# A change to a kernel

A Trainium2 kernel in raw Bass. Each change is traced through the code before it is run; then its result is given, and at the end why.

## The inputs

From the reference program:

~~~python
D_MODEL = 1024
BATCH = 1
SEQ = 512
DEPTH = 2
N_GROUPS = 4
GROUP_WIDTH = D_MODEL // N_GROUPS
D_MIX = N_GROUPS * GROUP_WIDTH
CONV_KERNEL = 31
MLA_HEADS = 4
MLA_NOPE = 64
MLA_ROPE = 32
MLA_V = GROUP_WIDTH // MLA_HEADS
MLA_Q_RANK = 192
MLA_KV_RANK = 128
DIFF_HEADS = 4
DIFF_HALF = GROUP_WIDTH // DIFF_HEADS // 2
DIFF_V = 2 * DIFF_HALF
POOL_WINDOWS = (2, 4, 8, 16)
POOL_GROUPS = len(POOL_WINDOWS)
POOL_CH = GROUP_WIDTH // POOL_GROUPS
REL_BUCKETS = 32
REL_MAX_DIST = 128
MEM_LEN = 256
XA_HEADS = 4
XA_HEAD_DIM = D_MODEL // XA_HEADS
D_FF = 2816
FFN_CONV = 3
QBLK = 128
ROPE_BASE = 10000.0
NEG_INF = -1e30
IN_SIZES = (2 * GROUP_WIDTH,
            MLA_Q_RANK, MLA_KV_RANK, MLA_ROPE,
            GROUP_WIDTH, GROUP_WIDTH, GROUP_WIDTH,
            GROUP_WIDTH)
D_IN = sum(IN_SIZES)
IN_SPLITS = tuple(int(s) for s in np.cumsum(IN_SIZES)[:-1])
kernel_name = 'hybrid_parallel_head_group_block'
~~~

The reference program's inputs, by name, type and shape:

~~~text
x: float32 [1, 512, 1024]
mem: float32 [1, 256, 1024]
positions: int32 [512]
rel_bias: float32 [32, 4]
norm_mix: float32 [2, 1024]
w_in: float32 [2, 1024, 1888]
w_out: float32 [2, 1024, 1024]
conv_dw: float32 [2, 31, 256]
conv_dw_b: float32 [2, 256]
conv_ln_g: float32 [2, 256]
conv_ln_b: float32 [2, 256]
conv_pw: float32 [2, 256, 256]
conv_pw_b: float32 [2, 256]
mla_q_norm: float32 [2, 192]
mla_w_uq: float32 [2, 192, 384]
mla_kv_norm: float32 [2, 128]
mla_w_ukv: float32 [2, 128, 512]
diff_lq1: float32 [2, 32]
diff_lk1: float32 [2, 32]
diff_lq2: float32 [2, 32]
diff_lk2: float32 [2, 32]
diff_subln: float32 [2, 64]
pool_w: float32 [2, 4, 64, 64]
pool_scale: float32 [2, 256]
norm_xa: float32 [2, 1024]
mem_norm: float32 [2, 1024]
xa_wq: float32 [2, 1024, 1024]
xa_wk: float32 [2, 1024, 1024]
xa_wv: float32 [2, 1024, 1024]
xa_wo: float32 [2, 1024, 1024]
norm_ffn: float32 [2, 1024]
ffn_up: float32 [2, 1024, 5632]
ffn_dw: float32 [2, 3, 5632]
ffn_dw_b: float32 [2, 5632]
ffn_down: float32 [2, 2816, 1024]
norm_final: float32 [1024]
~~~

## The kernel

This version passes the check below. Parts that the changes do not touch are left out, as marked.

~~~python
from contextlib import ExitStack
import math
import numpy as np
import concourse.bass as bass
from concourse import mybir
F32 = mybir.dt.float32
F32R = mybir.dt.float32r
BF16 = mybir.dt.bfloat16
I32 = mybir.dt.int32
ACT = mybir.ActivationFunctionType
ALU = mybir.AluOpType
AX = mybir.AxisListType
P = 128
D = 1024
S = 512
# ... lines 16 to 31 left out
N_IN, N_WK, N_WV, N_OUT, N_WQ, N_WO, N_UP = 0, 15, 23, 31, 39, 47, 55
# ... lines 33 to 36 left out
N_LAST = N_UP + GROUPS * N_GROUP
N_END = N_LAST + 2 * REST + KT
GROUP_TILES = [GROUP] * GROUPS + [REST]
VCOLS = {}
_n = 0
for _name, _w in (("g_next", 8), ("conv_b", 2), ("ln_g", 2), ("ln_b", 2), ("pw_b", 2), ("qn", 2),
                  ("kvn", 1), ("subln", 1), ("li", 1), ("one_li", 1), ("pscale", 2), ("g_xa", 8),
                  ("g_mem", 8), ("g_ffn", 8), ("dw", 2 * TAPS), ("lam", 4 * 32), ("ffn", 8 * FT)):
    VCOLS[_name] = _n
    _n += _w
NV = _n
CCOLS = {}
_n = 0
for _name, _w in (("ident", P), ("ones", P), ("bones", P), ("pair", P), ("invf", 1), ("phase", 1),
                  ("phase_rad", 1), ("sign", 1), ("tb", 1), ("invw", 2), ("inv16", 32), ("eps6", 1),
                  ("eps5", 1), ("rel", 4), ("relprev", 4),
                  ("keep", 1), ("ahead", 1), ("turn", 1), ("rel0", 1), ("g0", 8)):
    CCOLS[_name] = _n
    _n += _w
NCC = _n
SW_UQ0, SW_UQ1, SW_K, SW_V, SW_PW, SW_POOL, NSW = 0, 512, 1024, 1280, 1536, 2048, 2304
# ... lines 58 to 76 stand in the diff
    V_BEFORE[_name] = _same[-1] if _same else None
V_FREED = {owner: [n for n, o in V_USES if o == owner] for owner in ("dve", "act", "root")}
ROOTS = V_FREED["root"]
PAIR_ENDS = ("mla0", "mla1", "diff0", "diff1")
# ... lines 81 to 87 stand in the diff
STEPS = 38
def pair_step(n):
    return 2 * n + 5 + int(n % 4 == 0)
def tile_at(u):
    return 2 * (u // 8) + u % 2, u // 2 % 4, u % 2
PAIR_AT = {pair_step(n): n for n in range(16)}
class Steps:
    def __init__(self, eng, sem):
        self.eng, self.sem, self.base, self.n = eng, sem, 0, 0
    def __call__(self, ins):
        self.n += 1
        ins.then_inc(self.sem, 1)
        self.eng.wait_ge(self.sem, self.base + self.n)
    def enter(self, base):
        self.saved, self.base, self.n = self.n, base, 0
    def leave(self, per, times):
        assert self.n == per, (self.n, per)
        self.n, self.base = self.saved + per * times, 0
def block_program(nc, xT, memT, pos, const, vecs, small, w_first, w_main, w_up, w_down, w_last, out):
    with ExitStack() as ctx:
        sem_list = []
# ... lines 109 to 128 left out
        b_hi, bh_at = sb("b_hi", [P, KT, S], F32R)
        b_lo, bl_at = sb("b_lo", [P, KT, S], F32R)
# ... lines 131 to 200 left out
        psum = ctx.enter_context(nc.psum_tensor("psum", [P, 8, 512], F32))
# ... lines 202 to 214 left out
        v_full, v_dve, v_act = sem("v_full"), sem("v_freed_by_dve"), sem("v_freed_by_act")
# ... lines 216 to 218 left out
        root, root_inv = sem("root_of_stat"), sem("root_inverted")
# ... lines 220 to 230 left out
        ud_done = sem("pool_differences")
        y_hi, y_lo = sem("y_hi"), sem("y_lo")
# ... lines 233 to 252 left out
        with nc.Block() as block:
# ... lines 254 to 278 left out
            def _(act):
# ... lines 280 to 306 left out
                act.activation(mroot[:], SC[0][:, 0:M], ACT.Sqrt, bias=c("eps6"), scale=1.0 / D).then_inc(root, 1)
                evicts(4, 6)
                act.wait_ge(angles, 1)
                act.activation(rope[64:P, :], rtmp[64:P, :], ACT.Sin).then_inc(root, 1)
                evicts(6, 8)
            @block.gpsimd
            def _(pool):
# ... lines 314 to 339 left out
                step(pool.tensor_scalar(turns, turns, magic, None, ALU.subtract))
# ... lines 341 to 354 left out
                pool.wait_ge(root, 2)
                pool.tensor_scalar(rope[rows, :], rope[rows, :], col("sign"), None, ALU.mult).then_inc(pads, 1)
            @block.vector
            def _(dve):
# ... lines 359 to 362 left out
                step(dve.tensor_tensor(delta[:], c("rel", 0, 4), c("relprev", 0, 4), ALU.subtract))
# ... lines 364 to 373 left out
                step(dve.tensor_scalar(posf[:, S:S + P], posf[:, S:S + P], c("turn"), c("tb"), ALU.mult, ALU.subtract))
                dve.wait_ge(tab_hi, 1)
                dve.tensor_tensor(ll[:], lf[:], lh[:].bitcast(F32), ALU.subtract).then_inc(tab_lo, 1)
# ... lines 377 to 386 left out
                def lower_x(k):
                    dve.wait_ge(x_hi, k + 1)
                    at = bass.ds(k, 1)
                    dve.scalar_tensor_tensor(a_lo[:, at, :], x_sb[:, at, :], cst[:, bass.ds(k + CCOLS["g0"], 1)],
                                             a_hi[:, at, :].bitcast(F32), ALU.mult, ALU.subtract).then_inc(x_lo, 1)
# ... lines 392 to 401 left out
                dve.wait_ge(root, 1)
# ... lines 403 to 429 left out
        with nc.Fori(0, L) as layer:
            with nc.Block() as block:
                def loads(n, b):
                    return (n - b) * 8
                def g_free(eng, n, owner):
                    if owner == "act":
                        eng.wait_ge(g_act, n - 2 - N_WK + 1)
                    else:
                        eng.wait_ge(g_dve, g_dve_count(n - 2, owner))
                def g_dve_count(n, phase):
                    return n + 1 if phase == "in" else n + 1 - (N_OUT - N_WK)
                @block.sync
                def _(sp):
# ... lines 443 to 454 left out
                    for n in range(4, N_WK):
                        load(n, n % 2, w_main[layer, IN_ORDER[n]])
                    loads_of(N_WK, 10, w_main, src_base=N_WK)
                    def load_bias(u):
                        if u in (0, 1):
                            sp.wait_ge(acc_done, 2)
                        elif u == 2:
                            sp.wait_ge(v_full, V_AT["stat_kv"] + 1)
                        elif u == 3:
                            sp.wait_ge(g_dve, N_WK)
# ... lines 465 to 468 left out
                    for n in range(25, 35):
                        load(n, n % 2, w_main[layer, n])
                        for u in BIAS_AFTER.get(n, ()):
# ... lines 472 to 485 left out
                def _(pool):
# ... lines 487 to 490 left out
                    def window_sums(i):
                        pool.wait_ge(g_dve, 8 + i)
                        u = ud[:, i, :]
                        step(pool.tensor_tensor(psa[:, 0:526], u[:, 1:527], u[:, 0:526], ALU.add))
                        if i == 0:
                            step(pool.tensor_tensor(psb[64:P, 0:524], psa[64:P, 2:526], psa[64:P, 0:524], ALU.add))
                        else:
                            step(pool.tensor_tensor(psb[:, 0:524], psa[:, 2:526], psa[:, 0:524], ALU.add))
                            step(pool.tensor_tensor(psa[:, 0:520], psb[:, 4:524], psb[:, 0:520], ALU.add))
                            step(pool.tensor_tensor(psb[64:P, 0:512], psa[64:P, 8:520], psa[64:P, 0:512], ALU.add))
                    def window_differences(i):
                        u = ud[:, i, :]
                        if i == 0:
                            wins = ((slice(0, 64), psa, 14), (slice(64, P), psb, 12))
                        else:
                            wins = ((slice(0, 64), psa, 8), (slice(64, P), psb, 0))
                        for rows, win, o in wins:
                            inv16 = cst[rows, CCOLS["inv16"] + 16 * i:CCOLS["inv16"] + 16 * i + 16]
                            invw = cst[rows, CCOLS["invw"] + i:CCOLS["invw"] + i + 1]
                            pool.tensor_tensor(win[rows, o:o + 16], win[rows, o:o + 16], inv16, ALU.mult)
                            step(pool.tensor_scalar(win[rows, o + 16:o + S], win[rows, o + 16:o + S], invw, None,
                                                    ALU.mult))
                            pool.tensor_tensor(u[rows, PPAD:PPAD + S], win[rows, o:o + S], u[rows, PPAD:PPAD + S],
                                               ALU.subtract).then_inc(ud_done, 1)
                        pool.wait_ge(ud_done, 2 * i + 2)
                    def upper(n):
                        pool.wait_ge(w_load[n % 2], loads(n, n % 2))
                        pool.wait_ge(g_full, n - 1)
                        pool.wait_ge(w_hi, n)
                        pool.tensor_copy(wh[:, n % 2].rearrange("p k m -> p (k m)"), raw[:, n % 2, :]).then_inc(w_hi, 1)
                    def lower(n):
                        pool.wait_ge(w_hi, n + 1)
                        pool.wait_ge(w_lo, n)
                        pool.tensor_tensor(wl[:, n % 2].rearrange("p k m -> p (k m)"), raw[:, n % 2, :],
                                           wh[:, n % 2].rearrange("p k m -> p (k m)").bitcast(F32),
                                           ALU.subtract).then_inc(w_lo, 1)
                    def sum_squares(norm):
                        for k in range(KT):
                            n = norm * KT + k
                            pool.wait_ge(sq_in, n + 1)
                            if k == 0:
                                pool.tensor_copy(ssum[:], sqx[:, 0, :]).then_inc(ss_in, 1)
# ... lines 533 to 546 stand in the diff
                    sum_squares(1)
                    sum_squares(2)
                @block.scalar
                def _(act):
                    def hi(n, b=None, width=KT * P):
                        b = n % 2 if b is None else b
                        if not isinstance(n, int) or n >= 2:
                            act.wait_ge(w_load[b], loads(n, b))
                            act.wait_ge(g_full, n - 1)
                        act.activation(wh[:, b].rearrange("p k m -> p (k m)")[:, 0:width], raw[:, b, 0:width],
                                       ACT.Copy).then_inc(w_hi, 1)
                    def v_wait(name):
                        act.wait_ge(v_full, V_AT[name] + 1)
                        return V[V_BANK[name]]
                    def roots(name, eps, scale, cols=4):
                        act.activation(thin[:, ROOTS.index(name), 0:cols], v_wait(name)[:, 0:cols], ACT.Sqrt, bias=eps,
                                       scale=scale).then_inc(root, 1)
                    def row_of(name):
                        act.activation(rbc[:], v_wait(f"{name}_row"), ACT.Copy).then_inc(v_act, 1)
                    def split_x(i, norm, gain):
                        n = norm * KT + i
# ... lines 568 to 593 left out
                    ps = v_wait("kr")
                    act.activation(km[64:P, :, :], ps[64:P, :].rearrange("p (o s) -> p o s", o=1)
                                   .broadcast_to([64, 4, S]), ACT.Copy).then_inc(v_act, 1)
                    for h in range(4):
                        act.activation(km[0:64, h, :], v_wait(f"kn{h}")[0:64, :], ACT.Copy).then_inc(v_act, 1)
                    for i in range(2):
                        act.activation(vm[:, 2 * i:2 * i + 2, :], v_wait(f"vm{i}").rearrange("p (t f) -> p t f", t=2),
# ... lines 601 to 606 left out
                    def pair_used(n):
                        if n % 4 < 3:
                            act.wait_ge(pv_done, 3 * (n // 4) + n % 4 + 1)
                        else:
                            act.wait_ge(v_full, V_AT[PAIR_ENDS[n // 4]] + 1)
# ... lines 612 to 616 left out
                        act.wait_ge(t_full, u + 1)
                        if u >= 4:
                            pair_used(u // 2 - 2)
                        act.activation(ptr[:, u % 4], TR[u % 2].rearrange("p (k q) -> p k q", k=4),
                                       ACT.Copy).then_inc(t_free, 1)
                    for t in range(STEPS):
                        if t < 16:
                            exp_map(t)
                        elif t < 32:
                            exp_map(2 * t - 16)
                            exp_map(2 * t - 15)
                        if 1 <= t < 17:
                            scale_rows(t - 1)
                        if TURN_LAG <= t < 32 + TURN_LAG:
                            evict_pt(t - TURN_LAG)
                        if t == 2:
                            act.wait_ge(memf_in, 16)
                            for k in range(KT):
                                if k < KT - 1:
                                    act.wait_ge(a_used, k + 1)
                                else:
# ... lines 638 to 649 stand in the diff
                        if t == 10:
                            act.wait_ge(lam_in, 2)
                            act.activation(lam[:, 2:4], lam[:, 0:2], ACT.Exp).then_inc(lam_e, 1)
# ... lines 653 to 672 stand in the diff
                            i = t // 8 - 3
                            act.activation(sqx[:, 0, :], v_wait(f"diff{i}"), ACT.Square).then_inc(sub_sq, 1)
                            if i == 1:
                                act.wait_ge(y_lo, 1)
                            act.activation(sqx[:, 1, :], V[V_BANK[f"diff{i}"]], ACT.Copy).then_inc(v_act, 1)
                        if t in VX_AT:
                            g = VX_AT[t]
                            act.activation(vx[:, :, GW * g:GW * g + GW],
                                           v_wait(f"vx{g}").rearrange("p (m f) -> p m f", m=2), ACT.Copy).then_inc(v_act, 1)
                        if t in (29, 37):
                            i = t // 37
                            roots(f"sub{i}", c("eps5"), 1.0 / 64, 8)
                        if t in (32, 37):
                            i = int(t == 37)
                            act.wait_ge(v_dve, V_FREED["dve"].index(f"sub{i}_row") + 1)
                            act.activation(b_hi[:, 4 + i, :], sqx[:, 1, :], ACT.Copy).then_inc(y_hi, 1)
                        n = CHUNK_AT.get(t)
                        if n is not None and n + 2 not in POOL_HI:
# ... lines 691 to 698 stand in the diff
                            act.activation(kx[:, n - N_WK, :] if i < 0 else vxt[:, i % 2, :], G[n % 2][:, 0:M],
                                           ACT.Copy).then_inc(g_act, 1)
                    act.wait_ge(w_hi, N_OUT + 2)
                    for i in range(KT):
                        n = N_OUT + i
                        hi(n + 2)
                        act.wait_ge(g_dve, g_dve_count(n, "out"))
                        split_x(i, 0, v("g_xa", i))
                    hi(N_WQ + 2)
                    roots("stat_xa", c("eps6"), 1.0 / D)
                    row_of("stat_xa")
                    for n in range(N_WQ + 1, N_WO):
                        hi(n + 2)
                    for t in range(11):
                        if t < 8:
                            act.wait_ge(xmax, t + 1)
                            act.wait_ge(t_full, 32 + t - 3 if t >= 4 else 32)
                            for q in range(2):
                                k = 2 * t + q
                                act.activation(ering[:, t % 4, M * q:M * q + M], SC[t % 2][:, M * q:M * q + M], ACT.Exp,
                                               bias=xneg[:, k:k + 1], accum_out=sums[:, 48 + k:49 + k]).then_inc(e_done, 1)
                        if 2 <= t < 10:
                            u = t - 2
                            act.wait_ge(t_full, 32 + u + 1)
                            act.wait_ge(v_full, V_AT[("diff1", "diff1", "xo1", "xo3")[u // 2]] + 1)
                            act.activation(pt[u // 2 % 2][:, 0:2, M * (u % 2):M * (u % 2) + M],
                                           TR[u % 2].rearrange("p (k q) -> p k q", k=2), ACT.Copy).then_inc(t_free, 1)
                        if t >= 4 and t % 2 == 0:
                            for i in range(t - 4, t - 2):
                                act.activation(b_hi[:, i, :], v_wait(f"xo{i}"), ACT.Copy).then_inc(o_hi, 1)
# ... lines 729 to 733 left out
                    def out_hi(jj, f):
                        act.wait_ge(act_in, f + 1)
                        act.activation(b_hi[:, bass.ds(jj, 1), :], prod[:].rearrange("p (o s) -> p o s", o=1),
# ... lines 737 to 771 left out
                def _(dve):
                    step = Steps(dve, dve_steps)
                    def lo(n, b=None):
                        b = n % 2 if b is None else b
                        dve.wait_ge(w_hi, n + 1)
                        dve.tensor_tensor(wl[:, b].rearrange("p k m -> p (k m)"), raw[:, b, :],
                                          wh[:, b].rearrange("p k m -> p (k m)").bitcast(F32),
                                          ALU.subtract).then_inc(w_lo, 1)
                    def v_wait(name):
                        dve.wait_ge(v_full, V_AT[name] + 1)
                        return V[V_BANK[name]]
                    def own_v(name):
                        dve.wait_ge(v_dve, V_FREED["dve"].index(name) + 1)
                    def inverse(name, cols=4):
                        r = ROOTS.index(name)
                        dve.wait_ge(root, r + 1)
# ... lines 788 to 794 left out
                    lo(0)
                    lo(1)
# ... lines 797 to 801 left out
                    def convolve(count):
                        for _ in range(min(count, len(taps))):
                            i, j = taps.pop(0)
                            win, w = conv_in[:, i, j:j + S], v("dw", TAPS * i + j)
                            if j == 0:
                                step(dve.tensor_scalar(acc[:, i, :], win, w, v("conv_b", i), ALU.mult, ALU.add))
                            else:
                                ins = dve.scalar_tensor_tensor(acc[:, i, :], win, w, acc[:, i, :], ALU.mult, ALU.add)
                                if j < TAPS - 1:
                                    step(ins)
                                else:
                                    ins.then_inc(acc_done, 1)
                    def latents():
                        row = v_wait("stat_q_row")
                        for i, rows in enumerate((slice(0, P), slice(0, 64))):
                            g = vec[rows, VCOLS["qn"] + i:VCOLS["qn"] + i + 1]
                            ins = dve.scalar_tensor_tensor(cq[rows, i, :], cq[rows, i, :], g, row[rows, :],
                                                           ALU.mult, ALU.mult)
                            ins.then_inc(qkv_n if i == 0 else v_dve, 1)
                        dve.scalar_tensor_tensor(ckv[:], ckv[:], v("kvn"), v_wait("stat_kv_row"), ALU.mult,
                                                 ALU.mult).then_inc(v_dve, 1)
                        dve.tensor_tensor(cq[64:P, 1, :], cq[64:P, 1, :], rope[64:P, :], ALU.mult).then_inc(kr_in, 1)
                    for n in range(12):
                        if n == 0:
# ... lines 826 to 831 stand in the diff
                            dve.wait_ge(g_dve, n + 1)
                            dve.tensor_tensor(places[n], places[n], sqx[:, i, :], ALU.mult).then_inc(glu_done, 1)
                            dve.wait_ge(glu_done, i + 1)
                        if n == 2:
                            dve.wait_ge(pads, 2)
                            for i in range(2):
                                step(dve.tensor_tensor(lqk[:, i, :], v("lam", 64 * i, 32), v("lam", 64 * i + 32, 32),
                                                       ALU.mult))
                                dve.tensor_reduce(lam[:, i:i + 1], lqk[:, i, :], AX.X, ALU.add).then_inc(lam_in, 1)
                            step(dve.tensor_tensor(lam[:, 5:6], v("subln"), v("one_li"), ALU.mult))
                        if n == 8:
                            inverse("stat_q")
                            inverse("stat_kv")
# ... lines 845 to 854 stand in the diff
                                                 mins[:, m:m + 1]).then_inc(s_seen, 1)
                    for t in range(STEPS + 1):
                        if t < 16:
                            if t >= RING:
                                dve.wait_ge(t_full, t - RING + 1)
                            negatives(t, ering[:, t % RING, :], mask[:, tile_at(t)[1], :], C_MLA)
                        elif t < 32:
                            u = t - 16
                            dve.wait_ge(bias_in[u % 4], u // 4 * 16 + 16)
                            if u >= 4:
                                dve.wait_ge(t_full, 16 + u - 4 + 1)
                            for m in range(2):
                                k = 2 * u + m
                                negatives(16 + k, dring[:, k % 8, :], bias[u % 4], C_DIFF)
                        if 1 <= t < 17:
                            m = t - 1
                            dve.wait_ge(e_done, m + 1)
                            dve.reciprocal(rec[:, m:m + 1], sums[:, m:m + 1]).then_inc(rec_in, 1)
                        elif 17 <= t < 33:
                            u, k = t - 17, 2 * t - 18
                            e0, e1 = dring[:, 2 * u % 8, :], dring[:, (2 * u + 1) % 8, :]
                            dve.wait_ge(e_done, k + 2)
                            dve.reciprocal(rec[:, k:k + 2], sums[:, k:k + 2]).then_inc(rec_in, 1)
                            dve.wait_ge(rec_in, 16 + u + 1)
# ... lines 879 to 898 stand in the diff
                                dve.scalar_tensor_tensor(acc[:, i, :], ps, -1.0 / GW, acc[:, i, :],
                                                         ALU.mult, ALU.add).then_inc(cent if i == 0 else v_dve, 1)
                            own_v("ln_mean")
                        if t in (13, 21):
                            i = t // 8 - 1
                            dve.wait_ge(y_hi, Y_AT[f"mla{i}"])
                            dve.tensor_tensor(b_lo[:, 2 + i, :], v_wait(f"mla{i}"), b_hi[:, 2 + i, :].bitcast(F32),
                                              ALU.subtract).then_inc(v_dve, 1)
                        if t == 14:
# ... lines 908 to 921 stand in the diff
                        if t in (30, 37):
                            inverse(f"sub{t // 37}", 8)
                        if t in (31, 37):
                            i = t // 37
                            row = v_wait(f"sub{i}_row")
                            dve.wait_ge(v_act, V_FREED["act"].index(f"diff{i}") + 1)
                            dve.scalar_tensor_tensor(sqx[:, 1, :], sqx[:, 1, :], lam[:, 5:6], row,
                                                     ALU.mult, ALU.mult).then_inc(v_dve, 1)
                        if t in (33, 38):
                            i = t // 38
                            dve.wait_ge(y_hi, Y_AT[f"diff{i}"])
                            dve.tensor_tensor(b_lo[:, 4 + i, :], sqx[:, 1, :], b_hi[:, 4 + i, :].bitcast(F32),
                                              ALU.subtract).then_inc(y_lo, 1)
# ... lines 935 to 940 stand in the diff
                        b = n % 2 if b is None else b
                        dve.wait_ge(g_full, n + 1)
                        at = bass.ds(i, 1)
                        dve.tensor_tensor(x_sb[:, at, :], x_sb[:, at, :], G[b].rearrange("p (o s) -> p o s", o=1),
                                          ALU.add).then_inc(g_dve, 1)
                    def split_x(i, norm, gain):
                        dve.wait_ge(x_hi, norm * KT + i + 1)
                        dve.scalar_tensor_tensor(a_lo[:, i, :], x_sb[:, i, :], gain, a_hi[:, i, :].bitcast(F32),
                                                 ALU.mult, ALU.subtract).then_inc(x_lo, 1)
                    for i in range(KT):
                        residual(i, N_OUT + i)
                        lo(N_OUT + i + 2)
                        split_x(i, 0, v("g_xa", i))
                    for i in range(KT):
                        n = N_WQ + i
                        lo(n + 2)
                        if i == 0:
                            inverse("stat_xa")
                            row_in("stat_xa")
                        dve.wait_ge(g_full, n + 1)
                        dve.scalar_tensor_tensor(qx[:, i, :], G[n % 2], C_XA, rbc[:], ALU.mult, ALU.mult).then_inc(g_dve, 1)
                    for t in range(11):
# ... lines 963 to 973 left out
                        if t >= 4 and t % 2 == 0:
                            for i in range(t - 4, t - 2):
                                dve.wait_ge(o_hi, i + 1)
                                dve.tensor_tensor(b_lo[:, i, :], v_wait(f"xo{i}"), b_hi[:, i, :].bitcast(F32),
                                                  ALU.subtract).then_inc(v_dve, 1)
                    for i in range(KT):
                        residual(i, N_WO + i)
                        lo(N_WO + i + 2)
                        split_x(i, 1, v("g_ffn", i))
                    def out_lo(jj, f):
                        dve.wait_ge(act_hi, f + 1)
                        at = bass.ds(jj, 1)
                        dve.tensor_tensor(b_lo[:, at, :], prod[:].rearrange("p (o s) -> p o s", o=1),
                                          b_hi[:, at, :].bitcast(F32), ALU.subtract).then_inc(act_lo, 1)
                    def up_pair(n, jj, f, first=False, tail=True):
                        step(dve.tensor_copy(fvec[:], vec[:, bass.ds(f * 8 + VCOLS["ffn"], 8)]))
                        for s in range(2):
# ... lines 991 to 995 left out
                            lo(n + s + 2, (N_UP + s) % 2)
# ... lines 997 to 1007 left out
                    for g in range(GROUPS + 1):
# ... lines 1009 to 1016 left out
                        if g < GROUPS:
                            n = base + 2 * tiles
                            for s in range(2):
                                residual(s, n + s)
                                lo(n + s + 2)
                            with dve.Fori(1, KT // 2) as j:
                                for s in range(2):
                                    residual(j * 2 + s, j * 2 + n + s, (N_UP + s) % 2)
                                    lo(j * 2 + n + s + 2, (N_UP + s) % 2)
                    for i in range(KT):
                        n = N_END - KT + i
                        residual(i, n)
                        if i < KT - 2:
                            lo(n + 2)
                        split_x(i, 2, v("g_next", i))
                @block.tensor
                def _(pe):
# ... lines 1034 to 1060 left out
                    def bank(name, first=True):
                        if first and V_BEFORE[name]:
                            before, owner = V_USES[V_AT[V_BEFORE[name]]]
                            freed = {"dve": v_dve, "act": v_act, "root": root}[owner]
# ... lines 1065 to 1107 left out
                    pe.wait_ge(v_dve, V_FREED["dve"].index("stat_q_row") + 1)
# ... lines 1109 to 1111 left out
                    pe.wait_ge(v_dve, V_FREED["dve"].index("stat_kv_row") + 1)
# ... lines 1113 to 1121 left out
                    def bank_seen(m):
                        if m >= 2:
                            pe.wait_ge(s_seen, m - 1)
# ... lines 1125 to 1140 left out
                            for place in range(2):
                                h = 2 * (n // 4 % 2) + place
                                last = pe.matmul(ps[64 * place:64 * place + 64, qb * P:qb * P + P],
                                                 vals[:, kb, 64 * h:64 * h + 64],
                                                 ptr[:, 2 * (n % 2) + place, kb, :], start=(kb == 0), stop=(kb == 3))
                        last.then_inc(pv_done if qb < 3 else v_full, 1)
                    def y_ready(k):
                        name = Y_ORDER[k]
                        if name.startswith("diff"):
                            pe.wait_ge(y_lo, Y_AT[name] - 6)
                        else:
                            pe.wait_ge(v_dve, V_FREED["dve"].index(name) + 1)
                    pe.wait_ge(v_act, V_FREED["act"].index("kn3") + 1)
                    pe.wait_ge(v_dve, V_FREED["dve"].index("uq3") + 1)
                    for t in range(STEPS):
                        if t < 16:
                            h, qb, _ = tile_at(t)
                            bank_seen(t)
                            pe.matmul(SC[t % 2], qm(h)[:, qb * P:qb * P + P], km[:, h, :], start=True,
                                      stop=True).then_inc(s_full, 1)
                        elif t < 32:
# ... lines 1162 to 1192 stand in the diff
                            pe.wait_ge(g_act, 8 + 2 * g + 2)
                            ps = bank(f"vx{g}")
                            for m in range(2):
                                for k in range(2):
# ... lines 1197 to 1204 stand in the diff
                        if t in (29, 37):
                            i = t // 37
                            pe.wait_ge(sub_sq, i + 1)
                            sums_of(f"sub{i}", (sqx[:, 0, :], c("bones", 0, P)[:, 0:P:64]))
                        if t == 31:
                            row_of("sub0", 2)
                        if t in PAIR_AT:
                            weighted_pair(PAIR_AT[t])
                        n = CHUNK_AT.get(t)
                        if n is not None:
                            if n < N_WK:
                                gemm(n, n % 2, a_hi, a_lo, free="in", used=a_used if n == N_WK - 1 else None)
                            else:
                                gemm(n, n % 2, memh, meml, M, "in" if n < N_WK + 2 else "act",
                                     ready=(lambda i: pe.wait_ge(m_lo, i + 1)) if n == N_WK else None)
                        if t == 34:
                            gemm(N_OUT, 1, b_hi, b_lo, free="act", tiles=Y_TILES[0:3], ready=y_ready, end=False)
                        if t == 35:
                            gemm(N_OUT, 1, b_hi, b_lo, tiles=Y_TILES[3:6], ready=y_ready, begin=False, end=False)
                        if t == 36:
                            gemm(N_OUT, 1, b_hi, b_lo, tiles=Y_TILES[6:7], ready=y_ready, begin=False, end=False)
                    gemm(N_OUT + 1, 0, b_hi, b_lo, free="act", tiles=Y_TILES[0:4], end=False)
                    row_of("sub1", 2)
                    gemm(N_OUT + 1, 0, b_hi, b_lo, tiles=Y_TILES[4:7], begin=False, end=False)
                    gemm(N_OUT, 1, b_hi, b_lo, tiles=Y_TILES[7:], ready=y_ready, begin=False)
                    gemm(N_OUT + 1, 0, b_hi, b_lo, tiles=Y_TILES[7:], begin=False)
                    gemms(N_OUT, KT, b_hi, b_lo, S, "out", lead=2)
# ... lines 1232 to 1269 left out
                    gemm(N_WO, 1, b_hi, b_lo, free="wo",
                         ready=lambda i: pe.wait_ge(v_dve, V_FREED["dve"].index(f"xo{i}") + 1))
                    gemm(N_WO + 1, 0, b_hi, b_lo, free="wo")
                    gemms(N_WO, KT, b_hi, b_lo, S, "wo", lead=2)
                    for g in range(GROUPS + 1):
# ... lines 1275 to 1283 left out
                        def down(s, part, begin=False, end=False):
                            gemm(n + s, 1 - s, b_hi, b_lo, free="down" if begin else None, tiles=part,
# ... lines 1286 to 1290 left out
                        gemms(base + 2 * tiles, KT, b_hi, b_lo, S, "down", tiles=range(tiles), lead=2)
            nc.all_engine_barrier(sems_to_clear=all_sems)
        with nc.Block() as block:
# ... lines 1294 to 1297 left out
            def _(act):
                act.wait_ge(v_full, 1)
                act.activation(rtmp[:], V[0], ACT.Sqrt, bias=c("eps6"), scale=1.0 / D).then_inc(root, 1)
            @block.vector
            def _(dve):
                dve.wait_ge(root, 1)
# ... lines 1304 to 1320 left out
def _layout(inputs):
    f = {k: np.asarray(a) for k, a in inputs.items()}
# ... lines 1323 to 1412 left out
def kernel(**inputs):
# ... lines 1414 to 1417 left out
    for name, a in _layout(inputs).items():
# ... lines 1419 to 1426 left out
~~~

## The check

Each version is built for the chip and then run in the instruction-level simulator with its race detector on. The run must end, and the outputs must be finite and agree with the reference within bounds. A version can fail by a data race, a semaphore race, a deadlock, NaN or inf, wrong values, a read of memory that it has not written, or a refusal by the build. The simulator fills memory that was never written with NaN and refuses most reads of bytes that still belong to an earlier tile. The race detector takes semaphore waits and drains, with what follows from them, as order. Queue order serves between TensorE's matmuls and transposes, except in the row-tile case below; on another engine it does not order a compute instruction's write after an earlier compute instruction's read, whatever the distance. It also counts as data races, when nothing orders them, two engines on one PSUM bank and 32-partition quadrant, reads included; two matmuls from different row tiles of one tiling mode into one bank and quadrant; and two Pool instructions in which different Q7 cores both read or both write the same 16 partitions, the cores being counted from each operand's start partition. A wait on an engine's compute instruction covers its earlier compute instructions. Most reads of SBUF or PSUM bytes last written under another tensor's name are refused, padding included.

## Change 1, to the kernel above

~~~diff
--- before.py
+++ after.py
@@ -58,19 +58,19 @@
 V_USES = ([("stat_mix", "root"), ("stat_mix_row", "act"), ("stat_q", "root"), ("stat_kv", "root"),
            ("stat_q_row", "dve"), ("stat_kv_row", "dve"), ("kr", "act"), ("uq0", "dve"),
            ("uq1", "dve"), ("uq2", "dve"), ("uq3", "dve")] + [(f"kn{h}", "act") for h in range(4)] +
-          [("vm0", "act"), ("vm1", "act"), ("ln_mean", "dve"), ("pool0", "dve"), ("ln_var", "root"),
-           ("ln_var_row", "dve"), ("pool1", "dve"), ("mla0", "dve"), ("vc0", "act"), ("vc1", "act"),
-           ("pw0", "dve"), ("pw1", "dve"), ("vx0", "act"), ("mla1", "dve"), ("vx1", "act"), ("diff0", "act"),
-           ("vx2", "act"), ("sub0", "root"), ("sub0_row", "dve"), ("diff1", "act"), ("vx3", "act"),
+          [("vm0", "act"), ("vm1", "act"), ("pool0", "dve"), ("pool1", "dve"), ("vc0", "act"), ("vc1", "act"),
+           ("mla0", "dve"), ("ln_mean", "dve"), ("ln_var", "root"), ("ln_var_row", "dve"), ("vx0", "act"),
+           ("mla1", "dve"), ("vx1", "act"), ("pw0", "dve"), ("pw1", "dve"), ("diff0", "act"), ("vx2", "act"),
+           ("sub0", "root"), ("sub0_row", "dve"), ("diff1", "act"), ("vx3", "act"),
            ("sub1", "root"), ("sub1_row", "dve"), ("stat_xa", "root"), ("stat_xa_row", "act")] +
           [(f"xo{i}", "dve") for i in range(8)] + [("stat_ffn", "root"), ("stat_ffn_row", "act")])
-Y_ORDER = {6: "pool0", 7: "pool1", 2: "mla0", 0: "pw0", 1: "pw1", 3: "mla1", 4: "diff0", 5: "diff1"}
+Y_ORDER = {6: "pool0", 7: "pool1", 2: "mla0", 3: "mla1", 0: "pw0", 1: "pw1", 4: "diff0", 5: "diff1"}
 Y_TILES = list(Y_ORDER)
 Y_AT = {name: i + 1 for i, name in enumerate(Y_ORDER.values())}
 V_AT = {name: i for i, (name, _) in enumerate(V_USES)}
 V_BANK = {name: i % 2 for name, i in V_AT.items()}
 V_BANK.update({name: int(name in ("mla0", "mla1", "diff0", "diff1"))
-               for name, i in V_AT.items() if V_AT["ln_mean"] <= i <= V_AT["sub1_row"]})
+               for name, i in V_AT.items() if V_AT["pool0"] <= i <= V_AT["sub1_row"]})
 V_BEFORE = {}
 for _name, _at in V_AT.items():
     _same = [b for b in V_AT if V_BANK[b] == V_BANK[_name] and V_AT[b] < _at]
@@ -81,7 +81,7 @@
 IN_ORDER = [0, 1, 2, 3, 4, 5, 6, 13, 14, 7, 8, 9, 10, 11, 12]
 CHUNK_AT = {t: 12 + i for i, t in enumerate((0, 1, 2, 3, 4, 5, 6, 7, 9, 11, 13, 15, 17, 19, 21, 23, 26, 29, 32))}
 VX_AT = {19: 0, 22: 1, 28: 2, 36: 3}
-POOL_LO = range(2, N_OUT + 2)
+POOL_LO = range(N_WK, N_OUT + 2)
 POOL_HI = range(25, N_OUT + 2)
 BIAS_AFTER = {25: (2, 3, 0, 1), 27: (4,), 28: (5, 6), 29: (7, 8), 30: (9, 10), 31: (11, 12, 13), 32: (14, 15)}
 TURN_LAG = 3
@@ -533,14 +533,13 @@
                             else:
                                 pool.wait_ge(ss_in, n)
                                 pool.tensor_tensor(ssum[:], ssum[:], sqx[:, k % 2, :], ALU.add).then_inc(ss_in, 1)
+                    for i in range(2):
+                        window_sums(i)
+                        window_differences(i)
                     for n in POOL_LO:
                         if n in POOL_HI:
                             upper(n)
                         lower(n)
-                        if n in (10, 12):
-                            window_sums(n // 2 - 5)
-                        if n in (11, 13):
-                            window_differences(n // 2 - 5)
                     sum_squares(0)
                     pool.wait_ge(g_full, N_WO + 1)
                     pool.memset(up[:, :, 0:2], 0.0).then_inc(up_pads, 1)
@@ -638,12 +637,12 @@
                                     act.wait_ge(g_full, N_WK)
                                 act.activation(memh[:, k, :], memf[:, k, :], ACT.Copy,
                                                scale=v("g_mem", k)).then_inc(m_hi, 1)
-                        if t in (5, 11):
-                            i = t // 11
+                        if t in (1, 3):
+                            i = t // 2
                             act.activation(b_hi[:, 6 + i, :], v_wait(f"pool{i}"), ACT.Copy,
                                            scale=v("pscale", i)).then_inc(y_hi, 1)
-                        if t in (13, 14):
-                            i = t - 13
+                        if t in (6, 8):
+                            i = t // 2 - 3
                             act.activation(vc[:, :, P * i:P * i + P],
                                            v_wait(f"vc{i}").rearrange("p (t f) -> p t f", t=4),
                                            ACT.Copy).then_inc(v_act, 1)
@@ -653,20 +652,20 @@
                         if t in (12, 20):
                             i = t // 8 - 1
                             act.activation(b_hi[:, 2 + i, :], v_wait(f"mla{i}"), ACT.Copy).then_inc(y_hi, 1)
-                        if t == 5:
+                        if t == 13:
                             act.wait_ge(v_dve, V_FREED["dve"].index("ln_mean") + 1)
                             for i in range(2):
                                 act.activation(sqx[:, i, :], acc[:, i, :], ACT.Square).then_inc(cent_sq, 1)
-                        if t == 7:
+                        if t == 15:
                             roots("ln_var", c("eps5"), 1.0 / GW)
-                        if t == 11:
+                        if t == 20:
                             act.wait_ge(cn, 1)
                             act.wait_ge(v_dve, V_FREED["dve"].index("ln_var_row") + 1)
                             for i in range(2):
                                 act.activation(sqx[:, i, :], sqx[:, i, :], ACT.Silu, bias=v("ln_b", i),
                                                scale=v("ln_g", i)).then_inc(silu, 1)
-                        if t in (15, 17):
-                            i = (t - 15) // 2
+                        if t in (23, 25):
+                            i = (t - 23) // 2
                             act.activation(b_hi[:, i, :], v_wait(f"pw{i}"), ACT.Identity,
                                            bias=v("pw_b", i)).then_inc(y_hi, 1)
                         if t in (28, 36):
@@ -691,8 +690,6 @@
                             hi(n + 2)
                         if n is not None and n >= N_WK:
                             act.wait_ge(g_full, n + 1)
-                            if n == N_WK + 4:
-                                act.wait_ge(ud_done, 4)
                             i = n - N_WV
                             if i >= 2:
                                 act.wait_ge(v_full, V_AT[f"vx{i // 2 - 1}"] + 1)
@@ -826,6 +823,7 @@
                             inverse("stat_mix")
                             row_in("stat_mix")
                         scaled(n, places[n])
+                        lo(n + 2)
                         if n in (1, 3):
                             i = n // 2
                             dve.wait_ge(gate_out, i + 1)
@@ -845,10 +843,10 @@
                         if n == 9:
                             latents()
                         if n >= 2:
-                            convolve({2: 3, 3: 3, 9: 2}.get(n, 5))
+                            convolve(3 if 4 <= n < 8 else 2 if n != 9 else 0)
                     for h in range(4):
                         dve.tensor_tensor(qm(h), v_wait(f"uq{h}"), rope[:], ALU.mult).then_inc(v_dve, 1)
-                        convolve(3)
+                        convolve(2)
                     def negatives(m, dst, add, scale):
                         dve.wait_ge(s_full, m + 1)
                         dve.tensor_tensor_reduce(dst, SC[m % 2], add, -scale, 3e38, ALU.add, ALU.min,
@@ -879,20 +877,20 @@
                             step(dve.tensor_scalar(e1, e1, rec[:, k + 1:k + 2], lam[:, 4:5], ALU.mult, ALU.mult))
                             dve.scalar_tensor_tensor(e0, e0, rec[:, k:k + 1], e1, ALU.mult,
                                                      ALU.add).then_inc(p_ready, 1)
-                        if t < 2:
-                            convolve(4)
+                        if t != 2:
+                            convolve(3)
                         if t == 2:
                             for k in range(KT):
                                 dve.wait_ge(m_hi, k + 1)
                                 dve.scalar_tensor_tensor(meml[:, k, :], memf[:, k, :], v("g_mem", k),
                                                          memh[:, k, :].bitcast(F32), ALU.mult,
                                                          ALU.subtract).then_inc(m_lo, 1)
-                        if t in (6, 12):
-                            i = t // 12
+                        if t in (2, 4):
+                            i = t // 2 - 1
                             dve.wait_ge(y_hi, Y_AT[f"pool{i}"])
                             dve.scalar_tensor_tensor(b_lo[:, 6 + i, :], v_wait(f"pool{i}"), v("pscale", i),
                                                      b_hi[:, 6 + i, :].bitcast(F32), ALU.mult, ALU.subtract).then_inc(v_dve, 1)
-                        if t == 4:
+                        if t == 13:
                             ps = v_wait("ln_mean")
                             dve.wait_ge(acc_done, 2)
                             for i in range(2):
@@ -908,14 +906,14 @@
                             dve.wait_ge(lam_e, 1)
                             step(dve.scalar_tensor_tensor(lam[:, 4:5], lam[:, 3:4], v("li"), lam[:, 2:3],
                                                           ALU.subtract, ALU.subtract))
-                        if t == 8:
+                        if t == 16:
                             inverse("ln_var")
-                        if t == 10:
+                        if t == 18:
                             row = v_wait("ln_var_row")
                             for i in range(2):
                                 dve.tensor_tensor(sqx[:, i, :], acc[:, i, :], row, ALU.mult).then_inc((cn, v_dve)[i], 1)
-                        if t in (16, 18):
-                            i = t // 2 - 8
+                        if t in (24, 26):
+                            i = t // 2 - 12
                             dve.wait_ge(y_hi, Y_AT[f"pw{i}"])
                             dve.scalar_tensor_tensor(b_lo[:, i, :], v_wait(f"pw{i}"), v("pw_b", i),
                                                      b_hi[:, i, :].bitcast(F32), ALU.add, ALU.subtract).then_inc(v_dve, 1)
@@ -935,6 +933,8 @@
                         n = CHUNK_AT.get(t)
                         if n is not None and n < N_WK:
                             scaled(n, places[n])
+                            if n + 2 not in POOL_LO:
+                                lo(n + 2)
                     dve.wait_ge(w_lo, N_OUT + 2)
                     assert not taps
                     def residual(i, n, b=None):
@@ -1162,31 +1162,31 @@
                             h, qb, _ = tile_at(t - 16)
                             if t == 16:
                                 pe.wait_ge(g_dve, 13)
-                            bank_seen(2 * t - 15)
                             for m in range(2):
+                                bank_seen(2 * t - 16 + m)
                                 rows = slice(64 * (h % 2) + 32 * m, 64 * (h % 2) + 32 * m + 32)
                                 pe.matmul(SC[m], qk[rows, h // 2, qb * P:qb * P + P], qk[rows, 2 + h // 2, :],
                                           start=True, stop=True).then_inc(s_full, 1)
                         if TURN_LAG <= t < 32 + TURN_LAG:
                             turn(t - TURN_LAG)
-                        if t in (5, 11):
-                            i = t // 11
+                        if t in (1, 3):
+                            i = t // 2
                             pe.wait_ge(ud_done, 2 * i + 2)
                             product(f"pool{i}", (sw[:, SW_POOL + P * i:SW_POOL + P * i + P], ud[:, i, PPAD:]))
-                        if t in (13, 14):
-                            i = t - 13
+                        if t in (6, 8):
+                            i = t // 2 - 3
                             pe.wait_ge(g_dve, 14 + i)
                             ps = bank(f"vc{i}")
                             for kb in range(4):
                                 last = pe.transpose(ps[:, P * kb:P * kb + P], vct[:, i, kb * P:kb * P + P], ident)
                             last.then_inc(v_full, 1)
-                        if t == 3:
+                        if t == 12:
                             pe.wait_ge(acc_done, 2)
                             product("ln_mean", (ones, acc[:, 0, :]), (ones, acc[:, 1, :]))
-                        if t == 7:
+                        if t == 15:
                             pe.wait_ge(cent_sq, 2)
                             sums_of("ln_var", (sqx[:, 0, :], one), (sqx[:, 1, :], one))
-                        if t == 9:
+                        if t == 17:
                             row_of("ln_var")
                         if t in VX_AT:
                             g = VX_AT[t]
@@ -1197,8 +1197,8 @@
                                     last = pe.transpose(ps[:, GW * m + P * k:GW * m + P * k + P],
                                                         vxt[:, k, P * m:P * m + P], ident)
                             last.then_inc(v_full, 1)
-                        if t in (15, 17):
-                            i = (t - 15) // 2
+                        if t in (23, 25):
+                            i = (t - 23) // 2
                             pe.wait_ge(silu, 2)
                             product(f"pw{i}", *[(sw[:, SW_PW + GW * k + P * i:SW_PW + GW * k + P * i + P],
                                                  sqx[:, k, :]) for k in range(2)])
~~~

### Trace

1. The diff, hunk by hunk.
 - V_USES is reordered from `pool0` to `pw1`; Y_ORDER puts `mla1` before `pw0`; the bank override starts at `pool0`. Touches V_AT, V_BANK, V_BEFORE, V_FREED and Y_AT (`v_full`, `v_dve`, `v_act`, `root`, `y_hi`).
 - POOL_LO goes from range(2, 33) to range(15, 33): who writes `wl`, increments `w_lo`.
 - Pool: window sums and differences run before the lower loop (`ud`, `psa`, `psb`, `ud_done`).
 - Act: steps of pool, vc, ln and pw blocks move; `act.wait_ge(ud_done, 4)` goes.
 - DVE: `lo(n + 2)` is added in both chunk places; tap counts change; pool, ln_mean, ln_var and pw blocks move.
 - PE: `bank_seen` goes inside the m loop; pool, vc, ln and pw blocks move.

2. Does `w_lo` still count chunk by chunk? DVE does lo(0), lo(1), then lo(n+2) for n=0..11, giving 2..13. In the step loop n=12 gives lo(14), since 14 is not in POOL_LO; n=13 gives 15, which Pool owns. Pool starts with lower(15), which waits `w_hi` 16 and `w_lo` 15. Its last is 32, and DVE then waits `w_lo` 33. One writer at a time, with a wait at the handover.

3. Can the added `lo` block DVE? After scaled(0) it waits `w_hi` 3, given by act hi(2), which waits g_full 1. At t=0 lo(14) needs act hi(14), which follows exp_map(0); DVE's negatives(0) comes earlier in the same step. Act's order among the first twelve chunks is left out, so nothing is claimed about it. From the PE side, an "in" gemm n+2 already needed scaled(n), and the new lo(n+2) stands right behind scaled(n).

4. Taps: are there enough before `assert not taps`, and does `acc_done` come in time? With 31 per group there are 62. In the twelve chunks: n=2,3 give 4, n=4..7 give 12, n=8 gives 2, n=9 none, n=10,11 give 4: 22. The uq loop gives 8: 30. Steps t=0,1 give 6: 36. The remaining 26 take t=3..11 at 3 each. So `acc_done` reaches 2 at DVE step 11, and PE's wait at t=12 has a source.

5. Pool windows first: `window_sums(0)` waits g_dve 8, and scaled(7) and scaled(8) supply 8 and 9 without needing Pool's `lower` any more, since DVE now lowers those chunks. PE at t=1 waits ud_done 2, at t=3 waits 4. The removed act wait at n=19 (t=7) is covered: act at t=3 waits `v_full` of pool1, whose matmul waited ud_done 4.

6. `bank_seen` per m: at t=16, m=0 waits s_seen 15 (map 14 read, the former occupant of SC[0]); m=1 waits 16 (map 15, SC[1]). At t=31 the waits are 45 and 46, for maps 44 and 45. Two row tiles of one step write different banks, and the next write of a bank follows DVE's read of it.

7. Does PE issue V uses in V_AT order? pool0 t=1, pool1 t=3, vc0 t=6, vc1 t=8; mla0 ends with pair 3 at pair_step 11; ln_mean t=12, ln_var 15, its row 17; vx0 at 19 stands before weighted_pair, and pair 7 ends mla1 at 19; vx1 22, pw0 23, pw1 25; pair 11 ends diff0 at 27; vx2 28. That agrees with the new list, so `v_full` counts are right. Banks: these are all 0 except the pairs, which hold 1.

8. `y_hi`: act writes pool0 t=1, pool1 t=3, mla0 t=12, mla1 t=20, pw0 t=23, pw1 t=25. New Y_AT: 1, 2, 3, 4, 5, 6. It agrees.

9. Does DVE increment `v_dve` in V_FREED["dve"] order? The list is now stat_q_row 0, stat_kv_row 1, uq0..uq3 2..5, pool0 6, pool1 7, mla0 8, ln_mean 9, ln_var_row 10, mla1 11, pw0 12, pw1 13. DVE's program: latents gives 1 and 2; the four `qm(h)` products give 3..6; pool0 at t=2 gives 7; pool1 at t=4 gives 8. Then t=13 holds two blocks. The first in the code is `if t == 13:` with `ps = v_wait("ln_mean")`, whose i=1 instruction does `.then_inc(cent if i == 0 else v_dve, 1)`: `v_dve` becomes 9. Next is `own_v("ln_mean")`. Only after it stands `if t in (13, 21):`, where mla0 is released.

10. What does that `own_v` wait for? `dve.wait_ge(v_dve, V_FREED["dve"].index(name) + 1)` with index 9 asks for 10. The value is 9. The tenth increment is mla0's `b_lo[:, 2 + i, :]` subtraction, behind this very wait on the same engine. Could an extra increment sit in a left-out line? In the passing code the same wait at t=4 asked for index 6 plus 1 = 7, and the six earlier releases plus ln_mean's own make exactly 7; the release count per use is one. An extra earlier increment would also let waits such as the one on uq3 pass one release early. Every V use that precedes and is owned by "dve" has its printed release. So 10 is never reached.

11. Does another engine rescue it? Only DVE releases "dve" uses. Act at t=13 waits on the same value 10 and stops too, before squaring `acc`. PE goes on to its t=14, where pair 4 opens mla1 in bank 1 and waits for mla0's release, 9: that is met wrongly by ln_mean's increment, yet act and DVE stand still, so PE soon stops too, at its cent_sq wait of t=15.

12. Remaining places. ln_var at t=15 waits cent_sq, which act never gives. The later order would be: ln_var_row t=18, mla1 t=21, pw0 t=24, pw1 t=26, agreeing with the list; only the mla0 and ln_mean pair is swapped.
 The early writes of `b_hi[:, 6]` at t=1 touch space whose sharing is in left-out lines; no fault there can be shown.

13. Weighing. The self-wait of DVE at step 13 is certain on every schedule: the queue waits for 10 while its own next block holds the tenth increment. PE's wait met by the wrong release is an order slip of the same pair, but no visible wrong read arises before the engines stop. The forecast is a hang in the first layer.

Verdict before the run: it deadlocks (chance of passing: 3 in 100).

### Result

The version failed with a data race.

~~~text
PsumBankConflict: PSUM bank conflict (core 0): PE WRITE(psum) and the earlier Activation READ(psum) both use PSUM bank 7, partitions 0-31, and nothing orders them: the earlier instruction is Activation instruction #131 and engine PE is only synchronized with Activation instructions through #130.
Prior Instruction I-2072 : ACT Activation wait:S[v_full]>=22 out=[dt.float32r@b_hi_52_set+1024:[[4096, 128], [1, 512]]] in=[dt.float32@psum_set+3584:[[4096, 128], [1, 512]], 0, 1, 0] func=ActivationFunctionType.Copy  update:S[y_hi]++1
Current Instruction I-4837 :  PE Matmult wait:S[v_freed_by_dve]>=9 out=[dt.float32@psum_set+3584:[[4096, 64], [1, 128]]] in=[dt.float32@ptr_81_set:[[2048, 128], [1, 128]], dt.float32@vm_85_set+128:[[1024, 128], [1, 64]]] start_tensor_calc=True stop_tensor_calc=False tile_size=(128, 64) tile_position=(0, 0) 
~~~

## Trying a fix

Steps 9 and 11 found it: `ln_mean`'s release makes `v_dve` 9, so PE's pair 4 passes `v_freed_by_dve>=9` and writes bank 7 unordered against Activation #131, `mla0`'s copy (`v_full` 22). `mla0`'s release must precede `ln_mean`'s; step 12 provides the copy and keeps the new list.

~~~diff
--- before.py
+++ after.py
@@ -898,5 +898,5 @@
                                                          ALU.mult, ALU.add).then_inc(cent if i == 0 else v_dve, 1)
                             own_v("ln_mean")
-                        if t in (13, 21):
+                        if t in (12, 21):
                             i = t // 8 - 1
                             dve.wait_ge(y_hi, Y_AT[f"mla{i}"])
~~~

`t // 8 - 1` gives 0 at 12 and 1 at 21. `mla0` now makes `v_dve` 9 after `y_hi` 3, and `ln_mean` makes it 10, so `own_v` passes. DVE at 12 waits on Act's copy at 12, fed by pair 3 at PE step 11; no cycle appears. Later releases follow the list. The remaining risk is left-out sharing of `acc`, now read until step 18, or of `sqx`, which the stopped run never reached. Chance of passing: 80 in 100.

The patched version passed the check.

The run confirms that the patch cures the race and the self-wait: `mla0`'s own release now makes `v_dve` 9. It was not run on a chip. It adds no wait and keeps the new list. It gives up one step of slack, since DVE now needs act's copy of the same step. The worry over `acc` and `sqx` sharing rested on left-out lines; the passing check bears out no fault there.

## Why change 1 failed

The deciding rule, from the stated check, is that two engines on one PSUM bank and quadrant need an order. The Trainium skill's page "PSUM — Partial Sum Buffer" counts simultaneous access as a hardware error.

Before the change `ln_mean` gave the seventh release at t=4 and `mla0` the eleventh at t=13, in list order, so `mla1` opened only behind `mla0`'s own release. The code would also hang on a chip (not run): DVE waits for 10 ahead of its own increment.

The trace in hindsight. Steps 9 to 11 found the swapped releases. Step 13 then dismissed PE's wrongly met wait as an order slip, because "no visible wrong read arises before the engines stop", and ranked the hang first.

That assumed a wrong value must be seen. The check needs only an unordered pair on one bank and quadrant.

PE gets there by the printed code. `pair_step(4)` is 14, and the pair's `ptr` tiles come from `evict_pt(8)` and `evict_pt(9)`, which act runs at t=11 and t=12. Act stops only later, at t=13, in the `ln_mean` wait. The matmul can therefore issue although DVE and act are about to stop for good.

Following whose reads the early 9 covers would have closed it: `mla0` is read by act's copy and by DVE's subtraction, and `ln_mean` waits for neither. The hang of step 10 also stands in the code, but the run stopped at the race. The patched version has neither fault.

To carry over. When uses that share one release semaphore are reordered in a table, compare the releasing engine's program order with it, from step to step and inside each step. Where a count is met by the wrong release, follow the waiting engine to its next access before ranking a hang first.
